# A change to a kernel

A Trainium2 kernel in raw Bass. Each change is traced through the code before it is run; then its result is given, and at the end why.

## The inputs

From the reference program:

~~~python
D_MODEL = 1024
BATCH = 1
SEQ = 1024
DEPTH = 1
MIX_W = D_MODEL
M_HEADS = 4
M_HEAD_DIM = MIX_W // (2 * M_HEADS)
M_W = M_HEADS * M_HEAD_DIM
M_CHUNK = 128
CONV_K = 5
N_GATE = 4 * M_HEADS
A_HEADS = 4
A_V_DIM = (MIX_W - M_W) // A_HEADS
A_NOPE = A_V_DIM
A_ROPE = A_NOPE // 2
A_W = A_HEADS * A_V_DIM
Q_LORA = 3 * D_MODEL // 8
KV_LORA = D_MODEL // 4
ROPE_BASE = 10000.0
Q_BLOCK = 128
N_GROUPS = 4
EXP_PER_GROUP = 8
N_EXPERTS = N_GROUPS * EXP_PER_GROUP
TOP_K = 2
D_EXPERT = D_MODEL // 2
MOE_BLOCK = 128
POS_OFFSET_MAX = 1024
LN_EPS = 1e-5
RMS_EPS = 1e-6
IN_SIZES = (M_W, M_W, M_W, M_W, N_GATE, Q_LORA, KV_LORA, A_ROPE)
N_IN = 4 * M_W + N_GATE + Q_LORA + KV_LORA + A_ROPE
kernel_name = 'hymba_mlstm_mla_hmoe_deepnorm_encoder'
_drawn_inputs = setup_inputs
def setup_inputs(seed: int = 0) -> dict:
    key = jax.random.key(seed)
    ks = iter(jax.random.split(key, 48))
    f32 = jnp.float32
    L, D = DEPTH, D_MODEL
    beta = (8.0 * DEPTH) ** -0.25
    def nrm(shape, scale):
        return scale * jax.random.normal(next(ks), shape, f32)
    x = nrm((BATCH, SEQ, D), 1.0)
    c = nrm((BATCH, D), 1.0)
    positions = (jnp.arange(SEQ, dtype=jnp.int32)[None, :]
                 + jax.random.randint(next(ks), (BATCH, 1), 0, POS_OFFSET_MAX, dtype=jnp.int32))
    fb = jnp.linspace(3.0, 6.0, M_HEADS, dtype=f32)
    zb = jnp.zeros((M_HEADS,), f32)
    gate_base = jnp.stack([zb, fb, zb, fb])
    return {
        'x': x,
        'c': c,
        'positions': positions,
        'w_ada': nrm((L, D, 6 * D), 0.5 * D ** -0.5),
        'b_ada': nrm((L, 6 * D), 0.02),
        'w_in': nrm((L, D, N_IN), D ** -0.5),
        'conv_w': nrm((L, CONV_K, 2 * M_W), CONV_K ** -0.5),
        'conv_b': nrm((L, 2 * M_W), 0.02),
        'gate_b': gate_base[None] + nrm((L, 4, M_HEADS), 0.1),
        'mh_norm_g': 1.0 + nrm((L, M_W), 0.02),
        'q_norm_g': 1.0 + nrm((L, Q_LORA), 0.02),
        'kv_norm_g': 1.0 + nrm((L, KV_LORA), 0.02),
        'w_uq': nrm((L, Q_LORA, A_HEADS * (A_NOPE + A_ROPE)), Q_LORA ** -0.5),
        'w_ukv': nrm((L, KV_LORA, A_HEADS * (A_NOPE + A_V_DIM)), KV_LORA ** -0.5),
        'attn_norm_g': 1.0 + nrm((L, A_W), 0.02),
        'w_out': nrm((L, MIX_W, D), beta * MIX_W ** -0.5),
        'ln1_g': 1.0 + nrm((L, D), 0.02),
        'ln1_b': nrm((L, D), 0.02),
        'w_rg': nrm((L, D, N_GROUPS), D ** -0.5),
        'b_rg': nrm((L, N_GROUPS), 0.01),
        'w_re': nrm((L, D, N_EXPERTS), D ** -0.5),
        'b_re': nrm((L, N_EXPERTS), 0.01),
        'w_gate': nrm((L, N_EXPERTS, D, D_EXPERT), D ** -0.5),
        'w_up': nrm((L, N_EXPERTS, D, D_EXPERT), D ** -0.5),
        'w_down': nrm((L, N_EXPERTS, D_EXPERT, D), beta * D_EXPERT ** -0.5),
        'ln2_g': 1.0 + nrm((L, D), 0.02),
        'ln2_b': nrm((L, D), 0.02),
    }
def setup_inputs(seed=0):
    import zlib
    import numpy as np
    out = dict(_drawn_inputs(seed))
    spreads = {}
    factors = {'conv_b': 8.0,
     'mh_norm_g': 22.0,
     'q_norm_g': 8.0,
     'kv_norm_g': 4.097,
     'attn_norm_g': 14.253,
     'b_rg': 8.0,
     'b_re': 5.828,
     'ln2_g': 7.73,
     'ln2_b': 7.83}
    for name, (base, spread) in spreads.items():
        noise = np.random.default_rng([zlib.crc32(name.encode()), seed]).standard_normal(out[name].shape)
        drawn = base * np.exp(spread * noise) if base else spread * noise
        out[name] = jnp.asarray(drawn.astype(out[name].dtype))
    for name, factor in factors.items():
        out[name] = (out[name] * factor).astype(out[name].dtype)
    return out
~~~

## The kernel

This version passes the check below. Parts that the changes do not touch are left out, as marked.

~~~python
from contextlib import ExitStack, contextmanager
import numpy as np
import concourse.bass as bass
from concourse import mybir
F32 = mybir.dt.float32
I32 = mybir.dt.int32
ALU = mybir.AluOpType
ACT = mybir.ActivationFunctionType
AX = mybir.AxisListType.X
P = 128
D = 1024
T = 1024
TT = T // P
KD = D // P
H = 4
HD = 128
QL, KVL, RO = 384, 256, 64
# ... lines 18 to 25 left out
ASCALE = (HD + RO) ** -0.5
BIG = 1e30
EARLY = 2 * D // 512
# ... lines 29 to 36 left out
PC = 256
# ... lines 38 to 67 left out
        self.eng, self.sem, self.n, self.off = eng, sem, 0, 0
    def link(self, ins):
        ins.then_inc(self.sem, 1)
        self.n += 1
        self.eng.wait_ge(self.sem, self.off + self.n if self.n else self.off)
# ... lines 73 to 88 left out
class Kernel:
    def __init__(self, nc, ins, out):
        self.nc, self.i, self.out = nc, ins, out
        self.ctx = ExitStack()
        self.live = []
        self.scratch_dram()
    def sb(self, name, shape, dt=F32, ctx=None):
        return (ctx or self.ctx).enter_context(self.nc.sbuf_tensor(name, shape, dt))
    def sem(self, name):
        self.live.append(self.nc.alloc_semaphore(name=name))
        return self.live[-1]
# ... lines 100 to 113 left out
            self.ps = self.ctx.enter_context(nc.psum_tensor("ps", [P, 8, 512], F32))
# ... lines 115 to 153 left out
    def c(self, at, n=P, parts=P):
        return self.cst[0:parts, at:at + n]
    def keep_clocked(self, bank, n):
        for _ in range(n):
            self.nc.tensor.matmul(self.ps[:, bank, :], self.c(C_ID), self.cst[:, 0:512], start=True, stop=True)
    def project_tokens(self):
        nc, ps, cst, mod = self.nc, self.ps, self.cst, self.mod
# ... lines 161 to 170 left out
        s_v, s_one, s_zr = self.sem("proj_dve"), self.sem("ones_col"), self.sem("zero_row_ready")
# ... lines 172 to 182 left out
        with ExitStack() as x, nc.Block() as block:
# ... lines 184 to 195 left out
            ident = self.c(C_ID)
            SH, SC = 0, 1
# ... lines 198 to 222 left out
            def _(dve):
                ch = Chain(dve, s_v)
                def normed(t):
# ... lines 226 to 236 left out
                    nc.vector.tensor_scalar(xn[:, j], xs[:, j], mv[:, 0:1], ve[:, 1:2], ALU.subtract, ALU.mult).then_inc(s_xn, 1)
                    dve.wait_ge(s_xn, t + 1)
                def turned(t):
                    dve.wait_ge(s_tr, t + 1)
                    nc.vector.tensor_copy(self.uT[:, 4:KD, t * P:(t + 1) * P], ps[:, 2 * t + 1, :].rearrange("p (k t) -> p k t", k=4)).then_inc(s_ud, 1)
# ... lines 242 to 255 left out
                def values(t, n, bank):
                    dve.wait_ge(s_g[0], n)
                    nc.vector.tensor_copy(self.vaug[:, t, :, 0:HD], ps[:, bank, :].rearrange("p (h d) -> p h d", h=H)).then_inc(s_e[0], 1)
# ... lines 259 to 291 left out
            def _(act):
# ... lines 293 to 298 left out
                def partial(i):
# ... lines 300 to 303 left out
                    nc.scalar.copy(part[:, i % 2, 0:n], ps[:, 7, 0:n]).then_inc(s_part, 1)
                def std(t):
                    act.wait_ge(s_var, t + 1)
                    nc.scalar.activation(ve[:, 1:2], ve[:, 0:1], ACT.Sqrt).then_inc(s_std, 1)
                def turned(t):
                    act.wait_ge(s_tr, t + 1)
                    nc.scalar.copy(self.uT[:, 0:4, t * P:(t + 1) * P], ps[:, 2 * t, :].rearrange("p (k t) -> p k t", k=4)).then_inc(s_ua, 1)
                def modulated(t):
                    act.wait_ge(s_tr, t + 1)
                    for k in range(4):
                        op = nc.scalar.activation(self.uT[:, k, t * P:(t + 1) * P], ps[:, 0, k * P:(k + 1) * P], ACT.Identity,
                                                  bias=modc[:, SH, k:k + 1], scale=modc[:, SC, k:k + 1])
# ... lines 316 to 319 left out
                def latents(t):
                    act.wait_ge(s_g[3], t + 1)
                    nc.scalar.copy(self.ckv[:, t, :], ps[:, 5, 0:256])
                    nc.scalar.copy(self.kr[:, t, :], ps[:, 5, 256:320]).then_inc(s_e[3], 1)
                def first_latents(t):
                    at = first_at[t][3][1]
                    nc.scalar.copy(self.ckv[:, t, CKV2:KVL], ps[:, 5, at:at + KVL - CKV2])
                    nc.scalar.copy(self.kr[:, t, :], ps[:, 5, at + KVL - CKV2:at + 208]).then_inc(s_e[3], 1)
# ... lines 328 to 354 left out
            def _(pe):
# ... lines 356 to 370 left out
                def turn(t, bank):
                    pe.wait_ge(s_xn, t + 1)
                    for k in range(KD):
                        mm = nc.tensor.transpose(ps[:, bank + k // 4, (k % 4) * P:(k % 4 + 1) * P], xn[:, t % 2, k * P:(k + 1) * P], ident)
                    mm.then_inc(s_tr, 1)
# ... lines 376 to 432 left out
    def project_channels(self, up):
        nc, ps = self.nc, self.ps
# ... lines 435 to 439 left out
        s_cw, s_v, s_pad = self.sem("conv_w_loaded"), self.sem("conv_dve"), self.sem("conv_pad")
# ... lines 441 to 461 left out
        with ExitStack() as x, nc.Block() as block:
# ... lines 463 to 487 left out
            ang, kk, tmp = rest[:, 0], rest[:, 1:3], rest[:, 3]
# ... lines 489 to 492 left out
            def _(sp):
# ... lines 494 to 525 left out
                for d in range(2):
                    at = d * (TT - 1) * P
                    sp.dma_start(self.mb0[:, d], self.md[d][:, at:at + P].partition_broadcast(P)).then_inc(self.s_mb[d][0], 16)
# ... lines 529 to 536 left out
            def _(pe):
                m_ = nc.tensor
# ... lines 539 to 560 left out
                m_.transpose(ps[0:64, 5, 0:P], ahc[:].rearrange("p d h c -> p (d h c)"), self.c(C_ID)).then_inc(s_at, 1)
# ... lines 562 to 564 left out
                m_.transpose(ps[:, 6, 0:64], mT[:], self.cst[0:64, C_ID:C_ID + 64]).then_inc(s_mc, 1)
# ... lines 566 to 573 left out
            def _(act):
# ... lines 575 to 578 left out
                a.activation(flat(nf[:]), flat(nf[:]), ACT.Exp).then_inc(s_e, 1)
                act.wait_ge(s_e, 1)
                a.activation(flat(nf[:]), flat(nf[:]), ACT.Ln, bias=1.0).then_inc(s_l, 1)
# ... lines 582 to 586 left out
                for c in range(7):
# ... lines 588 to 591 left out
                    a.copy(raw[:, j, 2:T + 2], ps[:, 2 * j:2 * j + 2, :].rearrange("p a b -> p (a b)")).then_inc(s_raw[j], 1)
# ... lines 593 to 596 left out
                a.copy(raw[:, 1, 2:T // 2 + 2], ps[:, 2, :]).then_inc(s_lraw, 1)
                act.wait_ge(s_mb, 1)
                a.activation(flat(self.emm[:]), flat(mcol[:, 0]), ACT.Exp, scale=-1.0).then_inc(s_fin, 1)
                act.wait_ge(s_f, 1)
                a.activation(flat(self.wg[:]), flat(self.wg[:]), ACT.Exp).then_inc(s_fin, 1)
                a.activation(flat(self.dec[:]), flat(self.dec[:]), ACT.Exp).then_inc(s_fin, 1)
                act.wait_ge(s_lmm, 2)
                a.copy(raw[:, 1, T // 2 + 2:T + 2], ps[:, 3, :]).then_inc(s_lraw, 1)
# ... lines 605 to 608 left out
            def _(dve):
# ... lines 610 to 612 left out
                v.memset(raw[:, :, T + 2:T + 4], 0.0).then_inc(s_pad, 1)
# ... lines 614 to 634 left out
                v.scalar_tensor_tensor(out=flat(lf[:]), in0=f, scalar=0.0, in1=flat(nf[:]), op0=ALU.min, op1=ALU.subtract).then_inc(s_lf, 1)
# ... lines 636 to 643 left out
                x1, x2, sn, cs = self.kr[:, :, 0:32], self.kr[:, :, 32:64], self.tab[:, 0], self.tab[:, 1]
# ... lines 645 to 682 left out
                def turned():
                    dve.wait_ge(s_at, 1)
                    v.tensor_copy(aT[:, 0:P], ps[0:64, 5, 0:P]).then_inc(s_atc, 1)
                    v.tensor_copy(aT[:, P:P + 1], ps[0:64, 5, P:P + 1]).then_inc(s_atc, 1)
# ... lines 687 to 695 left out
                def factors():
# ... lines 697 to 701 left out
                    for d in range(2):
                        ch.link(v.tensor_tensor(self.wg[:, d], self.acol[:, d], mend[:, d, 1], ALU.subtract))
                        op = v.tensor_tensor(self.dec[:, d], self.mext[:, d, 1:TT + 1, :], mend[:, d, 1], ALU.subtract)
# ... lines 705 to 711 left out
                turned()
# ... lines 713 to 721 left out
    def mlstm(self, up):
        nc, ps = self.nc, self.ps
        N = ("mm", "w", "a", "sc", "kt", "p", "kw", "q", "o", "cm", "h", "cn")
        S = {n: [self.sem(f"ml_{n}{d}") for d in range(2)] for n in N}
        s_mb = self.s_mb
        s_v, s_c0 = self.sem("ml_dve"), self.sem("ml_state0")
# ... lines 728 to 738 left out
        with ExitStack() as x, nc.Block() as block:
            sb = lambda n, s: self.sb(n, s, ctx=x)
            mb1, w, ab, p, q, kw = (sb(n, [P, 2, H, P]) for n in ("m_spread_odd", "W", "ab", "pT", "qs", "kw"))
# ... lines 742 to 751 left out
            cols = lambda i, d: slice(chunk(i, d) * P, (chunk(i, d) + 1) * P)
            @block.sync
            def _(sp):
                def modulation(n):
                    if n > 1:
                        sp.wait_ge(s_lp, n - 1)
                    at = EARLY * 512 + n * PC
                    sp.dma_start(w_late[n % 2], w_ada[:, :, at:at + PC]).then_inc(s_lw[n % 2], 16)
# ... lines 760 to 764 left out
                def bias(r):
                    at = EARLY * 512 + r * D
                    sp.dma_start(late_rows[r], self.i["b_ada"][at:at + D].partition_broadcast(P)).then_inc(s_lb[r], 16)
                maxima(*HALVES[2])
                maxima(*HALVES[3])
                bias(0)
# ... lines 771 to 773 left out
                for k in range(len(HALVES) - 2):
# ... lines 775 to 777 left out
                    if k % 4 == 1 and k // 4 < 3:
                        bias(k // 4 + 1)
# ... lines 780 to 785 left out
            def _(act):
                a = nc.scalar
                def decays(i, d):
# ... lines 789 to 792 left out
                    for h in range(H):
                        op = a.activation(ab[:, d, h, :], mb[i % 2][:, d, h, :], ACT.Exp, bias=self.mext[:, d, c + 1, h:h + 1], scale=-1.0)
                    op.then_inc(S["a"][d], 1)
                    act.wait_ge(S["mm"][d], i + 1)
                    for h in range(H):
                        op = a.activation(w[:, d, h, :], w[:, d, h, :], ACT.Exp, bias=self.acol[:, d, c, h:h + 1], scale=-1.0)
# ... lines 799 to 808 left out
                def kept(i, d):
# ... lines 810 to 812 left out
                    a.copy(self.hdir[:, 1 - d, chunk(i, d), :], ps[:, d, :]).then_inc(s_keep[d], 1)
# ... lines 814 to 819 left out
                for k in range(len(HALVES)):
# ... lines 821 to 825 left out
                    a.copy(part[:], ps[:, 7, 0:PC]).then_inc(s_lpc, 1)
# ... lines 827 to 830 left out
                    if k == len(HALVES) - 4:
                        a.copy(tn[:, QL + KVL:].rearrange("p (a b c) -> p a b c", a=1, b=2), self.kr2[:, 0:1]).then_inc(s_kr, 1)
# ... lines 833 to 839 left out
            def _(pe):
                t = nc.tensor
                def scores(i, d):
                    if i >= TT // 2:
                        return
                    if i > 0:
                        pe.wait_ge(S["p"][d], i)
                        pe.wait_ge(s_keep[d], i)
                    for h in range(H):
                        m = t.matmul(ps[:, d, h * P:(h + 1) * P], self.qkT[:, 4 + h, cols(i, d)], self.qkT[:, h, cols(i, d)], start=True, stop=True)
                    m.then_inc(S["sc"][d], 1)
# ... lines 851 to 906 left out
                scores(0, 0)
                key_turns(0, 0)
                scores(0, 1)
# ... lines 910 to 912 left out
                for k, (i, d) in enumerate(HALVES):
# ... lines 914 to 919 left out
                    if k + 2 < len(HALVES):
                        scores(*HALVES[k + 2])
# ... lines 922 to 924 left out
            def _(dve):
                v = nc.vector
                ch = Chain(dve, s_v)
# ... lines 928 to 989 left out
                                        ALU.mult).then_inc(s_n, 1)
                    rows(i, d)
                    state(i, d)
                    if k + 2 < len(HALVES):
                        weighted(*HALVES[k + 2])
# ... lines 995 to 1000 stand in the diff
        nc, ps = self.nc, self.ps
        s_w, s_wkv, s_gg, s_v = self.sem("w_uq_loaded"), self.s_wkv, self.s_gg, self.sem("lat_dve")
        s_n, s_kr, s_tr, s_cT = self.s_lat
        s_tre = self.sem("krT_copied")
        s_qn, s_kn, s_qr, s_va = (self.sem(n) for n in ("qn_product", "kn_product", "qr_product", "va_product"))
        s_qne, s_kne, s_qrot, s_vae, s_qrt, s_qrte = (self.sem(n) for n in ("qn_copied", "kn_copied", "qr_rotated", "va_copied", "qr_transposed", "qrT_copied"))
        self.qnT = self.sb("qnT", [P, TT + 1, H, P], ctx=at)
        self.qrT = self.sb("qrT", [P, TT + 1, 2, P], ctx=at)
        self.knT = self.sb("knT", [P, H, T], ctx=at)
        self.krT = self.sb("krT", [P, T], ctx=at)
        self.va = self.sb("va", [P, TT, H * HD], ctx=at)
        s_cen, s_sq, s_var, s_std = (self.sem(n) for n in ("mln_centred", "mln_squared", "mln_var", "mln_std"))
        NL = QL // P + KVL // P
        with ExitStack() as x, nc.Block() as block:
            wq = self.sb("w_uq", [P, QL // P, H * (HD + RO)], ctx=x)[:]
            wkv = self.wkv
            sq = self.sb("mln_sq", [P, H, HD], ctx=x)[:]
            sm = self.sb("mln_sum", [P, 2, H], ctx=x)
            by_head = lambda ap: ap.rearrange("p (h e) -> p h e", h=H)
# ... lines 1020 to 1028 stand in the diff
                sp.dma_start(wq, self.i["w_uq"].rearrange("(k p) n -> p k n", p=P)).then_inc(s_w, 16)
            @block.gpsimd
            def _(pool):
                nc.gpsimd.memset(self.qnT[:, TT:TT + 1], 0.0)
                nc.gpsimd.memset(self.qrT[:, TT:TT + 1], 0.0)
            @block.vector
            def _(dve):
                v = nc.vector
                ch = Chain(dve, s_v)
                for s in (s_kne, s_qrot):
                    dve.sem_inc(s, 1)
                def norm(t):
                    dve.wait_ge(s_tr, t)
                    ch.link(v.tensor_tensor(tn[:, 0:QL].unsqueeze(1), self.cq[:, bass.ds(t, 1), :],
                                            self.rlat[:, 0, bass.ds(t, 1)].unsqueeze(2).to_broadcast([P, 1, QL]), ALU.mult))
                    v.tensor_tensor(tn[:, QL:QL + KVL].unsqueeze(1), self.ckv[:, bass.ds(t, 1), :],
                                    self.rlat[:, 1, bass.ds(t, 1)].unsqueeze(2).to_broadcast([P, 1, KVL]), ALU.mult).then_inc(s_n, 1)
                def rotate(t):
# ... lines 1047 to 1063 stand in the diff
                    ch.link(v.tensor_scalar_mul(sm[:, 0], sm[:, 0], 1.0 / HD))
                    v.tensor_tensor(hf(t), hf(t), bc(sm[:, 0]), ALU.subtract).then_inc(s_cen, 1)
                    dve.wait_ge(s_cen, t + 1)
                def variance(t):
                    dve.wait_ge(s_sq, t + 1)
                    ch.link(v.tensor_reduce(sm[:, 1], sq, AX, ALU.add))
# ... lines 1070 to 1078 left out
                for t in range(TT):
                    if t > 0 and t + 1 < TT:
                        norm(t + 1)
                    gated(t)
                    if t + 1 < TT:
                        centred(t + 1)
# ... lines 1085 to 1090 stand in the diff
                for s in (s_qne, s_vae, s_tre, s_qrte):
                    act.sem_inc(s, 1)
                def key_tile(t):
                    act.wait_ge(s_tr, t)
                    a.copy(tn[:, QL + KVL:].rearrange("p (a b c) -> p a b c", a=1, b=2), self.kr2[:, bass.ds(t, 1)]).then_inc(s_kr, 1)
                def turned(t, j):
                    act.wait_ge(s_tr, t + 1)
                    for l in range(NL):
                        op = a.mul(cT[j][:, l, :], ps[:, l // 4, (l % 4) * P:(l % 4 + 1) * P], gg[:, l:l + 1])
# ... lines 1100 to 1111 stand in the diff
                        act.wait_ge(s_var, t)
                    a.activation(sq, hf(t), ACT.Square).then_inc(s_sq, 1)
                def std(t):
                    act.wait_ge(s_var, t + 1)
                    a.activation(sm[:, 1], sm[:, 1], ACT.Sqrt).then_inc(s_std, 1)
                a.copy(self.krT[:, 0:P], ps[:, NL // 4, (NL % 4) * P:(NL % 4 + 1) * P]).then_inc(s_tre, 1)
# ... lines 1118 to 1132 stand in the diff
                ident = self.c(C_ID)
                pe.sem_inc(s_qrt, 1)
                nq = QL // P
                def turn(t):
                    pe.wait_ge(s_n, t + 1)
                    pe.wait_ge(s_kr, t + 1)
                    pe.wait_ge(s_tre, t + 1)
                    for j in range(NL + 1):
                        m = m_.transpose(ps[:, j // 4, (j % 4) * P:(j % 4 + 1) * P], tn[:, j * P:(j + 1) * P], ident)
                    m.then_inc(s_tr, 1)
                def products1(t, j):
                    pe.wait_ge(s_cT, t + 1)
                    pe.wait_ge(s_wkv, 16)
                    pe.wait_ge(s_kne, t + 1)
                    for h in range(H):
                        for k in range(KVL // P):
                            m = m_.matmul(ps[:, 3, h * P:(h + 1) * P], wkv[:, k, h * 256:h * 256 + P], cT[j][:, nq + k, :],
                                          start=k == 0, stop=k == KVL // P - 1)
                    m.then_inc(s_kn, 1)
                    pe.wait_ge(s_vae, t + 1)
                    for k in range(KVL // P):
                        m = m_.matmul(ps[:, 5, :], cT[j][:, nq + k, :], wkv[:, k, :].rearrange("p (h e) -> p h e", h=H)[:, :, HD:],
                                      start=k == 0, stop=k == KVL // P - 1)
                    m.then_inc(s_va, 1)
                    pe.wait_ge(s_w, 16)
                    pe.wait_ge(s_qrot, t + 1)
                    for k in range(nq):
                        m = m_.matmul(ps[:, 4, 0:H * RO], cT[j][:, k, :], wq[:, k, :].rearrange("p (h e) -> p h e", h=H)[:, :, HD:],
# ... lines 1161 to 1195 stand in the diff
                sp.dma_start(self.wo[:], self.i["w_out"].rearrange("(k p) n -> p k n", p=P)).then_inc(self.s_wo, 16)
# ... lines 1197 to 1213 stand in the diff
                    m.then_inc(s_t, 1)
                def out(n, h):
                    j = h % 2
                    pe.wait_ge(s_oe, n + 1)
# ... lines 1218 to 1226 stand in the diff
                        pe.wait_ge(s_p, n + 1)
                        turn(0)
# ... lines 1229 to 1235 stand in the diff
                        out(n, 2 * g)
                        pe.wait_ge(s_ta, n + 2)
                        out(n + 1, 2 * g + 1)
# ... lines 1239 to 1250 stand in the diff
                        a.copy(pT[:, 0, 4:8, :], ps[:, 5, :].rearrange("p (k t) -> p k t", k=4)).then_inc(s_ta, 1)
                    else:
                        a.copy(pT[:, 1].rearrange("p k t -> p (k t)"), ps[:, 4:6, :].rearrange("p a b -> p (a b)")).then_inc(s_ta, 1)
# ... lines 1254 to 1275 stand in the diff
                def out(n, t, h):
                    j = h % 2
# ... lines 1278 to 1286 stand in the diff
                        n = t * H + 2 * g
                        turned(n)
                        dve.wait_ge(s_oe, n + 2)
# ... lines 1290 to 1297 stand in the diff
    def output_projection(self):
        nc, ps, mod = self.nc, self.ps, self.mod
        s_x, s_w, s_ag, s_row, s_v, s_osq, s_oms, s_ostd, s_oan = (self.sem(n) for n in (
            "x_all_loaded", "w_router_loaded", "attn_g_loaded", "ln1_rows_loaded", "op_dve", "oa_squared", "oa_var", "oa_std", "oa_normed"))
        s_ht, s_hT, s_y, s_ye = (self.sem(n) for n in ("h_half_turned", "hT_half_ready", "y_half_product", "y_half_read"))
# ... lines 1303 to 1307 left out
        with ExitStack() as x, nc.Block() as block:
            sb = lambda n, s: self.sb(n, s, ctx=x)
            x1 = sb("x1", [P, TT, D])
# ... lines 1311 to 1326 left out
            def _(sp):
                sp.dma_start(ag[:], self.i["attn_norm_g"].partition_broadcast(P)).then_inc(s_ag, 16)
                sp.dma_start(x1[:], self.i["x"].rearrange("(t p) d -> p t d", p=P)).then_inc(s_x, 16)
# ... lines 1330 to 1336 left out
                for t in range(TT):
                    sp.wait_ge(s_x1, t + 1)
                    sp.dma_start(x1_t[t], x1[:, t, :]).then_inc(s_x1st, 16)
# ... lines 1340 to 1346 left out
            def _(act):
                a = nc.scalar
                def squared(t):
                    if t > 0:
                        act.wait_ge(s_osq, t)
                    a.activation(sqh[:], self.oa[:, t, :], ACT.Square, accum_out=ro[:, t:t + 1]).then_inc(s_osq, 1)
                def turned(t):
                    for half in range(2):
                        act.wait_ge(s_ht, 2 * t + half + 1)
                        if t > 1:
                            act.wait_ge(s_y, 2 * (t - 1))
                        a.copy(hT[:, t % 2, 4 * half:4 * half + 4, :].rearrange("p k t -> p (k t)"), ps[:, half, :]).then_inc(s_hT, 1)
# ... lines 1359 to 1364 left out
                def u2_turned(t):
                    for half in range(2):
# ... lines 1367 to 1369 left out
                        a.copy(uT[:, 4 * half:4 * half + 4].rearrange("p k t -> p (k t)"), ps[:, 4 + half, :]).then_inc(s_uT, 1)
                def logits(t):
                    act.wait_ge(s_l, t + 1)
                    a.copy(self.lg[:, t, :], ps[:, 6, 0:NG + E]).then_inc(s_le, 1)
                squared(0)
                act.wait_ge(s_oms, 1)
                a.activation(ro[:, 0:1], ro[:, 0:1], ACT.Sqrt).then_inc(s_ostd, 1)
                turned(0)
                for t in range(1, TT):
                    squared(t)
                act.wait_ge(s_oms, 2)
                a.activation(ro[:, 1:TT], ro[:, 1:TT], ACT.Sqrt).then_inc(s_ostd, 1)
                for t in range(TT):
                    if t + 1 < TT:
                        turned(t + 1)
# ... lines 1385 to 1394 left out
            def _(pe):
                m_ = nc.tensor
                ident = self.c(C_ID)
                def turn(t):
                    for half, rows in enumerate((self.hm, self.oa)):
                        if half:
                            if t == 0:
                                self.keep_clocked(7, 4)
                            pe.wait_ge(s_oan, t + 1)
                        if t > 0:
                            pe.wait_ge(s_hT, 2 * (t - 1) + half + 1)
                        for k in range(4):
                            m = m_.transpose(ps[:, half, k * P:(k + 1) * P], rows[:, t, k * P:(k + 1) * P], ident)
                        m.then_inc(s_ht, 1)
                def products(t, half):
                    if t > 0:
                        pe.wait_ge(s_ye, 2 * (t - 1) + half + 1)
                    for k in range(KD):
                        if half == 0 and k % 4 == 0:
                            pe.wait_ge(s_hT, 2 * t + k // 4 + 1)
                        m = m_.matmul(ps[:, 2 + half, :], hT[:, t % 2, k, :], wo[:, k, half * 512:half * 512 + 512], start=k == 0, stop=k == KD - 1)
                    m.then_inc(s_y, 1)
                def u2_turn(t):
                    for half in range(2):
# ... lines 1419 to 1421 left out
                        for k in range(4 * half, 4 * half + 4):
                            m = m_.transpose(ps[:, 4 + half, (k % 4) * P:(k % 4 + 1) * P], u2[:, t % 2, k * P:(k + 1) * P], ident)
                        m.then_inc(s_ut, 1)
                def logits(t):
# ... lines 1426 to 1429 left out
                    for k in range(KD):
                        if k % 4 == 0:
                            pe.wait_ge(s_uT, 2 * t + k // 4 + 1)
                        m = m_.matmul(ps[:, 6, 0:NG + E], uT[:, k, :], wr[:, k, :], start=k == 0, stop=k == KD - 1)
                    m.then_inc(s_l, 1)
                turn(0)
                pe.wait_ge(self.s_wo, 16)
                for t in range(TT):
                    products(t, 0)
                    if t + 1 < TT:
                        turn(t + 1)
# ... lines 1441 to 1446 left out
                self.keep_clocked(7, 8)
# ... lines 1448 to 1450 left out
            def _(dve):
                v = nc.vector
                ch = Chain(dve, s_v)
# ... lines 1454 to 1469 left out
                def gained(src, gain):
                    ch.link(v.scalar_tensor_tensor(out=z[:], in0=src, scalar=mv[:, 0:1], in1=gain, op0=ALU.subtract, op1=ALU.mult))
# ... lines 1472 to 1474 left out
                for t in range(TT):
                    for half in range(2):
                        cs = slice(half * 512, half * 512 + 512)
                        dve.wait_ge(s_y, 2 * t + half + 1)
                        v.tensor_tensor(z[:, cs], ps[:, 2 + half, :], mod[:, 2, cs], ALU.mult).then_inc(s_ye, 1)
                        dve.wait_ge(s_ye, 2 * t + half + 1)
                        ch.link(v.scalar_tensor_tensor(out=z[:, cs], in0=x1[:, t, cs], scalar=ALPHA, in1=z[:, cs], op0=ALU.mult, op1=ALU.add))
                        ch.link(v.bn_stats(st[:, half, :], z[:, cs]))
# ... lines 1483 to 1486 left out
                    v.scalar_tensor_tensor(out=x1[:, t, :], in0=z[:], scalar=ve[:, 0, 1:2], in1=b1[:], op0=ALU.mult, op1=ALU.add).then_inc(s_x1, 1)
                    dve.wait_ge(s_x1, t + 1)
                    for half in range(2):
                        ch.link(v.bn_stats(st[:, half, :], x1[:, t, half * 512:half * 512 + 512]))
                    factors(1, s_v2, s_s2, t)
                    gained(x1[:, t, :], mod[:, 4, :])
# ... lines 1493 to 1495 left out
                    for half in range(2):
                        ks = slice(4 * half, 4 * half + 4)
# ... lines 1498 to 1500 left out
    def experts(self):
        nc, ps, ctx = self.nc, self.ps, self.ctx
        s_v, s_d, s_e, s_d2, s_e2, s_A, s_rank, s_cols, s_rows, s_tbl = (self.sem(n) for n in (
# ... lines 1504 to 1523 left out
        s_cv, s_var, s_std, s_o, s_st = (self.sem(n) for n in ("cb_dve", "varC", "stdC", "out_ready", "out_stored"))
# ... lines 1525 to 1527 left out
        with ExitStack() as x, nc.Block() as block:
# ... lines 1529 to 1572 left out
            x1 = wg[:].rearrange("p a k f -> p (a k f)").rearrange("p (t d) -> p t d", t=TT)
# ... lines 1574 to 1580 left out
            entry = lambda eng, row, b, hi: eng.value_load(tbl[0:1, row, bass.ds(b, 1)], min_val=0, max_val=hi)
            @block.sync
            def _(sp):
# ... lines 1584 to 1587 left out
                for j, (src, dst) in enumerate(((wg_d, wg), (wu_d, wu), (wd_d, wd))):
                    sp.dma_start(dst[:, 1], src[bass.ds(first, 1)].rearrange("a p k f -> p (a k) f")).then_inc(s_w[j], 16)
                sp.wait_ge(s_tbl, 7)
                n = count(sp)
                with turns(sp, n) as b:
# ... lines 1593 to 1595 left out
                    sp.dma_start(lwg[:], wg_d[bass.ds(le, 1)].rearrange("a p k f -> p (a k) f")).then_inc(s_lgu, 16)
                    sp.dma_start(lwu[:], wu_d[bass.ds(le, 1)].rearrange("a p k f -> p (a k) f")).then_inc(s_lgu, 16)
                    sp.wait_ge(s_lY, b + 1)
                    sp.dma_start(lwd[:], wd_d[bass.ds(le, 1)].rearrange("a p k f -> p (a k) f")).then_inc(s_ld, 16)
                    new = entry(sp, 3, b, 1)
                    with sp.If(new > 0):
# ... lines 1602 to 1604 left out
                        for j, (src, dst) in enumerate(((wg_d, wg), (wu_d, wu), (wd_d, wd))):
# ... lines 1606 to 1608 left out
                            sp.dma_start(dst[:, bass.ds(buf, 1)].rearrange("p a k f -> p (a k) f"),
                                         src[bass.ds(e, 1)].rearrange("a p k f -> p (a k) f")).then_inc(s_w[j], 16)
                sp.wait_ge(s_G, n + 1)
                for t in range(TT):
                    sp.dma_start(x1[:, t], self.x1d[t * P:(t + 1) * P, :]).then_inc(s_x1[t], 16)
# ... lines 1614 to 1617 left out
                for t in range(TT):
                    sp.wait_ge(s_o, t + 1)
# ... lines 1620 to 1670 left out
            def _(pe):
                m_ = nc.tensor
                ident = self.c(C_ID)
                def turn():
                    for k in range(KD):
                        m = m_.transpose(ps[:, k // 4, (k % 4) * P:(k % 4 + 1) * P], xg[:, k * P:(k + 1) * P], ident)
                    m.then_inc(s_xt, 1)
# ... lines 1678 to 1684 left out
                m_.matmul(ps[:, 1, 0:TT * E], self.c(C_ONE), Af, start=True, stop=True).then_inc(s_rank, 1)
# ... lines 1686 to 1797 left out
            def _(act):
                a = nc.scalar
                ident = self.c(C_ID)
                a.mul(al[:], ident, ALPHA).then_inc(s_al, 1)
                act.wait_ge(s_d, 1)
                a.activation(gx[:, 1], gx[:, 1], ACT.Exp).then_inc(s_e, 1)
                act.wait_ge(s_d2, 1)
                a.activation(eg[:], eg[:], ACT.Exp).then_inc(s_e2, 1)
# ... lines 1806 to 1809 left out
                a.copy(xT[:].rearrange("p k t -> p (k t)"), ps[:, 0:2, :].rearrange("p a b -> p (a b)")).then_inc(s_xT, 1)
                act.wait_ge(s_lxt, 1)
                a.copy(xlT[:].rearrange("p k t -> p (k t)"), ps[:, 7, 0:KD * LC]).then_inc(s_lxT, 1)
                with turns(act, n) as b:
# ... lines 1814 to 1817 left out
                    a.copy(xT[:].rearrange("p k t -> p (k t)"), ps[:, 0:2, :].rearrange("p a b -> p (a b)")).then_inc(s_xT, 1)
# ... lines 1819 to 1822 left out
                    a.copy(xlT[:].rearrange("p k t -> p (k t)"), ps[:, 0, 0:KD * LC]).then_inc(s_lxT, 1)
                def diagonals(t):
                    if t > 1:
                        act.wait_ge(s_sum, t - 1)
                    for k in range(2):
                        a.mul(dg[:, t % 2, k, :], ident, self.wts[:, k, t:t + 1]).then_inc(s_dg, 1)
# ... lines 1829 to 1835 left out
            def _(dve):
# ... lines 1837 to 1849 left out
                v.tensor_tensor(gx[:, 1], g4, b3(gm[:], NG), ALU.subtract).then_inc(s_d, 1)
# ... lines 1851 to 1862 left out
                v.tensor_tensor(eg[:], mk[:, 1], mk[:, 0], ALU.subtract).then_inc(s_d2, 1)
# ... lines 1864 to 1938 left out
                for at, j in ((0, 0), (6, 1), (1, 2), (3, 3), (2, 4)):
                    v.tensor_copy(tbl[:, at], row(j)).then_inc(s_tbl, 1)
# ... lines 1941 to 1969 left out
                for t in range(TT):
# ... lines 1971 to 1977 left out
                    v.scalar_tensor_tensor(out=z[:, t], in0=rows, scalar=mv[:, 0:1], in1=self.g2[:], op0=ALU.subtract, op1=ALU.mult).then_inc(s_read, 1)
# ... lines 1979 to 1981 left out
                    v.scalar_tensor_tensor(out=z[:, t], in0=z[:, t], scalar=ve[:, j, 1:2], in1=self.b2[:], op0=ALU.mult, op1=ALU.add).then_inc(s_o, 1)
# ... lines 1983 to 1999 left out
~~~

## The check

Each version is built for the chip and then run in the instruction-level simulator with its race detector on. The run must end, and the outputs must be finite and agree with the reference within bounds. A version can fail by a data race, a semaphore race, a deadlock, NaN or inf, wrong values, a read of memory that it has not written, or a refusal by the build. The simulator fills memory that was never written with NaN and refuses most reads of bytes that still belong to an earlier tile.

## Change 1, to the kernel above

~~~diff
--- before.py
+++ after.py
@@ -995,6 +995,10 @@
                 modulated(len(HALVES) - 1)
     def attention(self):
         with ExitStack() as at:
+            self.qs, self.qrs = self.sb("qs_tile", [P, H, P], ctx=at), self.sb("qrs_tile", [P, 2, P], ctx=at)
+            self.pb = self.sb("probs", [P, 2, T], ctx=at)
+            self.mx, self.nm, self.rs = (self.sb(n, [P, 2], ctx=at) for n in ("mx", "nm", "rs"))
+            self.s_q, self.s_S, self.s_nm, self.s_p = (self.sem(n) for n in ("q_tile", "pair_scores", "neg_max", "probs"))
             self.latent_projections(at)
             self.attend()
     def latent_projections(self, at):
@@ -1020,9 +1024,11 @@
             hf, hb, hm = (lambda t: by_head(self.hdir[:, 0, t, :])), (lambda t: by_head(self.hdir[:, 1, t, :])), (lambda t: by_head(self.hm[:, t, :]))
             bc = lambda ap: ap.unsqueeze(2).to_broadcast([P, H, HD])
             gg = self.lat_g
+            qn_bank = lambda t: {TT - 2: 7, TT - 1: 5}.get(t, 2)
             tn = self.lat_tile
             cT = [self.latT0, self.sb("latT_odd", [P, NL, P], ctx=x)]
-            qr = self.sb("qr_tile", [P, H, RO], ctx=x)
+            qr = self.sb("qr_tile", [P, 2, H, RO], ctx=x)
+            qr_of = lambda t: qr[:, t % 2]
             tmp = self.sb("qr_tmp", [P, H, 32], ctx=x)
             @block.sync
             def _(sp):
@@ -1047,17 +1053,18 @@
                     dve.wait_ge(s_kn, t + 1)
                     v.tensor_copy(self.knT[:, :, bass.ds(t * P, P)], ps[:, 3, :].rearrange("p (h t) -> p h t", h=H)).then_inc(s_kne, 1)
                     dve.wait_ge(s_qr, t + 1)
-                    dve.wait_ge(s_qrt, t + 1)
+                    if t > 1:
+                        dve.wait_ge(s_qrt, t)
                     pq = ps[:, 4, 0:H * RO].rearrange("p (h e) -> p h e", h=H)
                     x1, x2 = pq[:, :, 0:32], pq[:, :, 32:64]
                     sn = self.tab[:, 0, bass.ds(t, 1), :].to_broadcast([P, H, 32])
                     cs = self.tab[:, 1, bass.ds(t, 1), :].to_broadcast([P, H, 32])
-                    ch.link(v.tensor_tensor(qr[:, :, 0:32], x1, cs, ALU.mult))
+                    ch.link(v.tensor_tensor(qr_of(t)[:, :, 0:32], x1, cs, ALU.mult))
                     ch.link(v.tensor_tensor(tmp[:], x2, sn, ALU.mult))
-                    ch.link(v.tensor_tensor(qr[:, :, 0:32], qr[:, :, 0:32], tmp[:], ALU.subtract))
-                    ch.link(v.tensor_tensor(qr[:, :, 32:64], x2, cs, ALU.mult))
+                    ch.link(v.tensor_tensor(qr_of(t)[:, :, 0:32], qr_of(t)[:, :, 0:32], tmp[:], ALU.subtract))
+                    ch.link(v.tensor_tensor(qr_of(t)[:, :, 32:64], x2, cs, ALU.mult))
                     ch.link(v.tensor_tensor(tmp[:], x1, sn, ALU.mult))
-                    v.tensor_tensor(qr[:, :, 32:64], qr[:, :, 32:64], tmp[:], ALU.add).then_inc(s_qrot, 1)
+                    v.tensor_tensor(qr_of(t)[:, :, 32:64], qr_of(t)[:, :, 32:64], tmp[:], ALU.add).then_inc(s_qrot, 1)
                 def centred(t):
                     ch.link(v.tensor_tensor(hf(t), hf(t), hb(t), ALU.add))
                     ch.link(v.tensor_reduce(sm[:, 0], hf(t), AX, ALU.add))
@@ -1085,6 +1092,9 @@
                     rotate(t)
                     if t + 1 < TT:
                         variance(t + 1)
+                dve.wait_ge(self.s_S, 1)
+                self.maximum(ch, 0)
+                self.maximum(ch, 1)
             @block.scalar
             def _(act):
                 a = nc.scalar
@@ -1100,12 +1110,17 @@
                     op.then_inc(s_cT, 1)
                     a.copy(self.krT[:, bass.ds(t * P, P)], ps[:, NL // 4, (NL % 4) * P:(NL % 4 + 1) * P]).then_inc(s_tre, 1)
                 def copies(t):
+                    values(t)
+                    queries(t)
+                def values(t):
                     act.wait_ge(s_va, t + 1)
                     a.copy(self.va[:, bass.ds(t, 1), :], ps[:, 5, :].rearrange("p (a n) -> p a n", a=1)).then_inc(s_vae, 1)
+                def queries(t):
                     act.wait_ge(s_qn, t + 1)
-                    a.copy(self.qnT[:, bass.ds(t, 1)], ps[:, 2, :].rearrange("p (a h t) -> p a h t", a=1, h=H)).then_inc(s_qne, 1)
+                    a.copy(self.qnT[:, bass.ds(t, 1)], ps[:, qn_bank(t), :].rearrange("p (a h t) -> p a h t", a=1, h=H)).then_inc(s_qne, 1)
                     act.wait_ge(s_qrt, t + 2)
-                    a.copy(self.qrT[:, bass.ds(t, 1)], ps[:, 6, 0:2 * P].rearrange("p (a b t) -> p a b t", a=1, b=2)).then_inc(s_qrte, 1)
+                    at = (t == TT - 1) * 2 * P
+                    a.copy(self.qrT[:, bass.ds(t, 1)], ps[:, 6, at:at + 2 * P].rearrange("p (a b t) -> p a b t", a=1, b=2)).then_inc(s_qrte, 1)
                 def squared(t):
                     act.wait_ge(s_cen, t + 1)
                     if t > 0:
@@ -1118,15 +1133,24 @@
                 key_tile(1)
                 squared(0)
                 std(0)
-                for t in range(TT):
-                    if t + 1 < TT:
-                        if t > 0:
-                            key_tile(t + 1)
-                        turned(t + 1, (t + 1) % 2)
-                        squared(t + 1)
-                    copies(t)
-                    if t + 1 < TT:
-                        std(t + 1)
+                for t in range(TT - 1):
+                    if t > 0:
+                        key_tile(t + 1)
+                    turned(t + 1, (t + 1) % 2)
+                    squared(t + 1)
+                    if t < TT - 2:
+                        copies(t)
+                    else:
+                        values(t)
+                    std(t + 1)
+                    if t == 0:
+                        a.copy(self.qs[:], self.qnT[:, 0])
+                        a.copy(self.qrs[:], self.qrT[:, 0]).then_inc(self.s_q, 1)
+                values(TT - 1)
+                self.exponent(act, 0, 0)
+                self.exponent(act, 1, 1)
+                queries(TT - 2)
+                queries(TT - 1)
             @block.tensor
             def _(pe):
                 m_ = nc.tensor
@@ -1161,35 +1185,63 @@
                                       start=k == 0, stop=k == nq - 1)
                     m.then_inc(s_qr, 1)
                 def products2(t, j):
-                    pe.wait_ge(s_qne, t + 1)
+                    if t < TT - 1:
+                        pe.wait_ge(s_qne, t + 1)
+                    else:
+                        pe.wait_ge(s_vae, TT + 1)
                     for h in range(H):
                         for k in range(nq):
-                            m = m_.matmul(ps[:, 2, h * P:(h + 1) * P], wq[:, k, h * 192:h * 192 + P], cT[j][:, k, :],
+                            m = m_.matmul(ps[:, qn_bank(t), h * P:(h + 1) * P], wq[:, k, h * 192:h * 192 + P], cT[j][:, k, :],
                                           start=k == 0, stop=k == nq - 1)
                     m.then_inc(s_qn, 1)
                     pe.wait_ge(s_qrot, t + 2)
-                    pe.wait_ge(s_qrte, t + 1)
+                    pe.wait_ge(s_qrte, t + 1 if t < TT - 1 else t)
+                    at = (t == TT - 1) * 2 * P
                     for pair in range(2):
-                        m = m_.transpose(ps[:, 6, pair * P:(pair + 1) * P], qr[:, 2 * pair:2 * pair + 2, :].rearrange("p h e -> p (h e)"), ident)
+                        m = m_.transpose(ps[:, 6, at + pair * P:at + (pair + 1) * P], qr_of(t)[:, 2 * pair:2 * pair + 2, :].rearrange("p h e -> p (h e)"), ident)
                     m.then_inc(s_qrt, 1)
-                for t in range(TT):
+                for t in range(TT - 2):
                     products1(t, t % 2)
-                    if t + 1 < TT:
-                        turn(t + 1)
+                    turn(t + 1)
                     products2(t, t % 2)
+                products1(TT - 2, 0)
+                turn(TT - 1)
+                products1(TT - 1, 1)
+                pe.wait_ge(s_kne, TT + 1)
+                pe.wait_ge(s_tre, TT)
+                pe.wait_ge(s_qne, TT - 1)
+                pe.wait_ge(self.s_q, 1)
+                self.pair_scores(0)
+                products2(TT - 2, 0)
+                products2(TT - 1, 1)
                 self.keep_clocked(7, 1)
+    def pair_scores(self, g):
+        ps, m_ = self.ps, self.nc.tensor
+        for j in range(2):
+            for half in range(2):
+                sl = slice(half * 512, half * 512 + 512)
+                m_.matmul(ps[:, 2 * j + half, :], self.qs[:, 2 * g + j, :], self.knT[:, 2 * g + j, sl], start=True, stop=False)
+        for half in range(2):
+            sl = slice(half * 512, half * 512 + 512)
+            for j in range(2):
+                lo = RO * j
+                m = m_.matmul(ps[:, 2 * j + half, :], self.qrs[lo:lo + RO, g, :], self.krT[lo:lo + RO, sl], start=False, stop=True)
+        m.then_inc(self.s_S, 1)
+    def maximum(self, ch, j):
+        v = self.nc.vector
+        ch.link(v.tensor_reduce(self.mx[:, j:j + 1], self.ps[:, 2 * j:2 * j + 2, :].rearrange("p a b -> p (a b)"), AX, ALU.max))
+        v.tensor_scalar_mul(self.nm[:, j:j + 1], self.mx[:, j:j + 1], -ASCALE).then_inc(self.s_nm, 1)
+    def exponent(self, act, n, j):
+        act.wait_ge(self.s_nm, n + 1)
+        self.nc.scalar.activation(self.pb[:, j, :], self.ps[:, 2 * j:2 * j + 2, :].rearrange("p a b -> p (a b)"), ACT.Exp,
+                                  bias=self.nm[:, j:j + 1], scale=ASCALE, accum_out=self.rs[:, j:j + 1]).then_inc(self.s_p, 1)
     def attend(self):
         nc, ps = self.nc, self.ps
-        s_q, s_S, s_nm, s_p, s_t, s_td, s_ta, s_o, s_oe, s_v = (self.sem(n) for n in (
-            "q_tile", "pair_scores", "neg_max", "probs", "probs_turned", "pT_dve", "pT_act", "attn_out", "attn_copied", "att_dve"))
+        s_q, s_S, s_nm, s_p = self.s_q, self.s_S, self.s_nm, self.s_p
+        s_t, s_td, s_ta, s_o, s_oe, s_v = (self.sem(n) for n in ("probs_turned", "pT_dve", "pT_act", "attn_out", "attn_copied", "att_dve"))
         with ExitStack() as x, nc.Block() as block:
-            qs = self.sb("qs_tile", [P, H, P], ctx=x)
-            qrs = self.sb("qrs_tile", [P, 2, P], ctx=x)
-            pb = self.sb("probs", [P, 2, T], ctx=x)
+            qs, qrs, pb, nm, rs = self.qs, self.qrs, self.pb, self.nm, self.rs
             pT = self.sb("probsT", [P, 2, TT, P], ctx=x)
-            mx = self.sb("mx", [P, 2], ctx=x)
-            nm = self.sb("nm", [P, 2], ctx=x)
-            rs = self.sb("rs", [P, 2], ctx=x)
             ri = self.sb("ri", [P, 2], ctx=x)
             @block.sync
             def _(sp):
@@ -1197,17 +1249,6 @@
             @block.tensor
             def _(pe):
                 m_ = nc.tensor
-                def scores(g):
-                    for j in range(2):
-                        for half in range(2):
-                            sl = slice(half * 512, half * 512 + 512)
-                            m_.matmul(ps[:, 2 * j + half, :], qs[:, 2 * g + j, :], self.knT[:, 2 * g + j, sl], start=True, stop=False)
-                    for half in range(2):
-                        sl = slice(half * 512, half * 512 + 512)
-                        for j in range(2):
-                            lo = RO * j
-                            m = m_.matmul(ps[:, 2 * j + half, :], qrs[lo:lo + RO, g, :], self.krT[lo:lo + RO, sl], start=False, stop=True)
-                    m.then_inc(s_S, 1)
                 def turn(j):
                     for k in range(TT):
                         m = m_.transpose(ps[:, 4 + k // 4, (k % 4) * P:(k % 4 + 1) * P], pb[:, j, k * P:(k + 1) * P], self.c(C_ID))
@@ -1218,9 +1259,6 @@
                     for k in range(TT):
                         m = m_.matmul(ps[:, 6 + j, 0:HD], pT[:, j, k, :], self.va[:, k, h * HD:(h + 1) * HD], start=k == 0, stop=k == TT - 1)
                     m.then_inc(s_o, 1)
-                pe.wait_ge(s_q, 1)
-                scores(0)
-                self.keep_clocked(6, 2)
                 with pe.Fori(0, TT) as t:
                     for g in range(2):
                         n = t * H + 2 * g
@@ -1229,7 +1267,7 @@
                         if g == 1:
                             pe.wait_ge(s_q, t + 2)
                         pe.wait_ge(s_p, n + 2)
-                        scores(1 - g)
+                        self.pair_scores(1 - g)
                         pe.wait_ge(s_td, t * 2 + g + 1)
                         pe.wait_ge(s_ta, n + 1)
                         turn(1)
@@ -1239,12 +1277,6 @@
             @block.scalar
             def _(act):
                 a = nc.scalar
-                a.copy(qs[:], self.qnT[:, 0])
-                a.copy(qrs[:], self.qrT[:, 0]).then_inc(s_q, 1)
-                def exponent(n, j):
-                    act.wait_ge(s_nm, n + 1)
-                    a.activation(pb[:, j, :], ps[:, 2 * j:2 * j + 2, :].rearrange("p a b -> p (a b)"), ACT.Exp,
-                                 bias=nm[:, j:j + 1], scale=ASCALE, accum_out=rs[:, j:j + 1]).then_inc(s_p, 1)
                 def turned(n, j):
                     act.wait_ge(s_t, n + 1)
                     if j == 0:
@@ -1254,22 +1286,19 @@
                 with act.Fori(0, TT) as t:
                     for g in range(2):
                         n = t * H + 2 * g
-                        exponent(n, 0)
-                        exponent(n + 1, 1)
                         turned(n, 0)
                         if g == 0:
                             act.wait_ge(s_S, t * 2 + 2)
                             a.copy(qs[:], self.qnT[:, bass.ds(t + 1, 1)].rearrange("p a h t -> p (a h) t"))
                             a.copy(qrs[:], self.qrT[:, bass.ds(t + 1, 1)].rearrange("p a h t -> p (a h) t")).then_inc(s_q, 1)
                         turned(n + 1, 1)
+                        self.exponent(act, n + 2, 0)
+                        self.exponent(act, n + 3, 1)
             @block.vector
             def _(dve):
                 v = nc.vector
                 ch = Chain(dve, s_v)
                 dve.sem_inc(s_oe, 2)
-                def maximum(j):
-                    ch.link(v.tensor_reduce(mx[:, j:j + 1], ps[:, 2 * j:2 * j + 2, :].rearrange("p a b -> p (a b)"), AX, ALU.max))
-                    v.tensor_scalar_mul(nm[:, j:j + 1], mx[:, j:j + 1], -ASCALE).then_inc(s_nm, 1)
                 def turned(n):
                     dve.wait_ge(s_t, n + 1)
                     v.tensor_copy(pT[:, 0, 0:4, :], ps[:, 4, :].rearrange("p (k t) -> p k t", k=4)).then_inc(s_td, 1)
@@ -1278,9 +1307,6 @@
                     dve.wait_ge(s_o, n + 1)
                     v.tensor_scalar(self.oa[:, bass.ds(t, 1), h * HD:(h + 1) * HD], ps[:, 6 + j, 0:HD].unsqueeze(1), ri[:, j:j + 1], None,
                                     ALU.mult).then_inc(s_oe, 1)
-                dve.wait_ge(s_S, 1)
-                maximum(0)
-                maximum(1)
                 with dve.Fori(0, TT) as t:
                     ch.enter(t, 3 * 2)
                     for g in range(2):
@@ -1290,8 +1316,8 @@
                         dve.wait_ge(s_p, n + 2)
                         ch.link(v.reciprocal(ri[:], rs[:]))
                         dve.wait_ge(s_S, t * 2 + g + 2)
-                        maximum(0)
-                        maximum(1)
+                        self.maximum(ch, 0)
+                        self.maximum(ch, 1)
                         out(n, t, 2 * g)
                         out(n + 1, t, 2 * g + 1)
                     ch.leave(TT)
~~~

### Trace

1. The diff, hunk by hunk.
   - `attention`: allocates `qs`, `qrs`, `pb`, `mx`, `nm`, `rs` and four semaphores before both stages.
   - Definitions: `qn_bank` gives tile 6 bank 7, tile 7 bank 5 and the rest bank 2. `qr` gets two slots by `t % 2`.
   - `rotate`: waits `s_qrt >= t` for t > 1 and writes `qr_of(t)`.
   - DVE tail: waits `s_S >= 1`, then two maxima over banks 0-1 and 2-3.
   - ACT: `copies` splits into `values` and `queries`; tile 7's rotary part is read from bank 6, columns 256-511. The loop now ends at t = 6, `qs`/`qrs` are copied in trip 0, and the two exponents precede `queries(6)` and `queries(7)`.
   - PE: products for tiles 6 and 7 are reordered around `pair_scores(0)`; new waits are added; `keep_clocked(7, 1)` stays last.
   - `attend`: the first scores, maxima and exponents leave; in the loop the exponents move to the end of each g as n+2 and n+3.

2. Slots of `qr`. `s_qrt` starts at 1, so the transposes of tile t bring it to t+2. Slot `t % 2` was last read by tile t-2, which brings it to t. `dve.wait_ge(s_qrt, t)` therefore fits: t = 2 needs 2, t = 7 needs 7, and 7 is tile 5's transpose, the last one in the PE loop `range(TT - 2)`. The slot reuse is covered.

3. Can the tail deadlock?
   - PE `products1(6)` needs `s_cT` 7, `s_kne` 7, `s_vae` 7 and `s_qrot` 7, all from tiles up to 6 or 5.
   - `turn(7)` needs `s_n` 8, `s_kr` 8 and `s_tre` 8. `norm(7)` opens DVE trip 6, `key_tile(7)` opens ACT trip 6, and `turned(6)` gives `s_tre` 8.
   - `products1(7)` needs `s_kne` 8 and `s_qrot` 8 from `rotate(6)`, which needs only `products1(6)` and `s_qrt` 6. It also needs `s_vae` 8 from `values(6)`.
   - `std(7)` needs `variance(7)`, which waits for `s_sq` 8, already issued by ACT.
   - `values(7)`, `rotate(7)`, scores, maxima and exponents then follow. No printed wait closes a cycle.

4. Banks 0-3 before `pair_scores(0)`.
   - `s_kne` starts at 1, so 9 means tile 7's keys have left bank 3. `s_qne` 7 means `queries(5)` has left bank 2.
   - `pe.wait_ge(s_tre, TT)` looks one short: initial 1, the tile 0 copy makes 2, and tile 7's `krT` copy makes 9, while the wait is for 8.
   - Is that copy unordered? ACT issues `squared(7)` after it. DVE waits `s_sq >= 8` in `variance(7)` before `rotate(7)`, whose increment makes `s_kne` 9. With ACT strictly FIFO, the copy is ordered through DVE. The short count is harmless.

5. `qs` and `qrs` in ACT trip 0. `queries(0)` writes `self.qnT` tile 0 with `.then_inc(s_qne, 1)` and `self.qrT` tile 0 with `.then_inc(s_qrte, 1)`.
   - `std(1)` follows, then `a.copy(self.qs[:], self.qnT[:, 0])`. The waits between are `s_qrt >= 2` and `s_var >= 2`. PE's transpose waited only for `s_qrte` 1, the initial value, and `variance(1)` waits for `squared(1)`, which precedes `queries(0)`.
   - Neither covers the writes just made. Formerly a block boundary stood between them.
   - The Trainium skill's VectorE page warns that a same-engine read after write needs a semaphore, and cites a ScalarE accumulator case; an intervening op removed the fault in its DVE measurements. Elsewhere this kernel waits on its own ACT semaphore, as in `act.wait_ge(s_e, 1)`. There are intervening ACT operations here, so this is a probable race by the detector rather than a certain wrong value.

6. Bank 5 for tile 7. Its old reader is `values(7)`, making `s_vae` 9, and `products2(7)` waits `pe.wait_ge(s_vae, TT + 1)` = 9. That reuse closes on the count.

7. Bank 6. Tile 6's transposes go to columns 0-255 after `s_qrte` 7. Tile 7's go to columns 256-511, also after only `s_qrte` 7 (`t` for the last tile).
   - `queries(6)` reads columns 0-255 once `s_qrt` is 8, while PE may write the other half for `s_qrt` 9. The bytes are disjoint but bank and quadrants are shared.
   - The PSUM page of the Trainium skill says such a TensorE write and ScalarE read collide even on disjoint columns. No wait separates them. ACT's long exponents may keep them apart in time, but nothing orders them.

8. Bank 7. Tile 6's queries are produced by `products2(6)` into `ps[:, qn_bank(t), ...]`, bank 7, giving `s_qn` 8 - 1 = 7 (no initial increment).
   - The reader is `queries(6)`: `act.wait_ge(s_qn, t + 1)`, then `ps[:, qn_bank(t), :]`, all 512 columns.
   - PE then runs `products2(7)`, whose waits are `s_vae` 9, `s_qrot` 9 and `s_qrte` 7. Next comes the unchanged `self.keep_clocked(7, 1)`, a matmul into `self.ps[:, bank, :]` with bank 7 and `start=True`: the whole bank that `queries(6)` reads.
   - Is there a wait for `s_qne` 8? PE's last wait on it is `pe.wait_ge(s_qne, TT - 1)`, value 7, meaning `queries(5)`. `s_qne` 8 is awaited nowhere on PE. `s_vae` 9 comes from `values(7)`, which ACT issues before the exponents and `queries(6)`.
   - So the read and the overwrite are unordered. ACT must first pass `exponent(1, 1)`, which waits for two 1024-column maxima, while PE has only 24 matmuls and four transposes before the filler. The overwrite will likely land first, and `qnT` tile 6 would also hold filler products. The unsynchronised pair exists on every schedule.

9. Attend loop. `s_S` is 1 on entry, then 17 in total; DVE's last wait is 7*2+1+2 = 17. ACT's last exponent has n+3 = 33, waiting `s_nm` 34, and DVE gives 2 + 32 = 34. A middle trip, n = 12: `turned(12, 0)` waits `s_t` 13 before `pb[:, 0]` is rewritten. DVE's reciprocal reads `rs` before issuing the maximum that releases the next exponent. The final exponents use zeroed tile 8, hence finite. This part holds.

10. Space and operands. The latent stage grows by about 12 KiB per partition, and its total cannot be formed from the printed lines. The new reads of PSUM are by ACT and DVE, which is legal, and `qs`, `pb` and `nm` are written before their first use.

11. Weighing. The build and the waits appear sound, so the run should reach the tail of the latent stage. The strongest fault is the full-bank overwrite of bank 7 by `keep_clocked(7, 1)` with no wait for `queries(6)`. The bank 6 sharing and the trip 0 ACT read after write point to the same class. Wrong values would be a consequence, but the race detector should report first. The forecast is a data race.

Verdict before the run: it fails with a data race (chance of passing: 4 in 100).

### Result

The version failed with a data race.

~~~text
RaceCondition: Single-core race (core 0)
READ(qnT) without proper synchronization with prior op WRITE(qnT) which is Activation instruction #323, but this READ is only synchronized with Activation instructions through #321.
Prior Instruction I-3150 : ACT TensorCopy wait:S[qn_product]>=1 out=[dt.float32@qnT_set:[[4608, 128], [1, 512]]] in=[dt.float32@ps_set+1024:[[4096, 128], [1, 512]]]  update:S[qn_copied]++1
Current Instruction I-3155 : ACT TensorCopy out=[dt.float32@qs_tile_set:[[512, 128], [1, 512]]] in=[dt.float32@qnT_set:[[4608, 128], [1, 512]]] 
~~~

## Trying a fix

Step 5 found it: I-3150, `queries(0)`, writes `qnT` tile 0, and I-3155 copies it to `qs_tile` synchronized only through #321, not #323. ACT must await `s_qne` 2 and `s_qrte` 2. Steps 7 and 8 need their own cures: another bank and a full `s_qne` count; `s_tre` becomes 9.

~~~diff
--- before.py
+++ after.py
@@ -1026,4 +1026,5 @@
             gg = self.lat_g
             qn_bank = lambda t: {TT - 2: 7, TT - 1: 5}.get(t, 2)
+            qr_bank = lambda t: 4 if t == TT - 1 else 6
             tn = self.lat_tile
             cT = [self.latT0, self.sb("latT_odd", [P, NL, P], ctx=x)]
@@ -1120,6 +1121,5 @@
                     a.copy(self.qnT[:, bass.ds(t, 1)], ps[:, qn_bank(t), :].rearrange("p (a h t) -> p a h t", a=1, h=H)).then_inc(s_qne, 1)
                     act.wait_ge(s_qrt, t + 2)
-                    at = (t == TT - 1) * 2 * P
-                    a.copy(self.qrT[:, bass.ds(t, 1)], ps[:, 6, at:at + 2 * P].rearrange("p (a b t) -> p a b t", a=1, b=2)).then_inc(s_qrte, 1)
+                    a.copy(self.qrT[:, bass.ds(t, 1)], ps[:, qr_bank(t), 0:2 * P].rearrange("p (a b t) -> p a b t", a=1, b=2)).then_inc(s_qrte, 1)
                 def squared(t):
                     act.wait_ge(s_cen, t + 1)
@@ -1145,4 +1145,6 @@
                     std(t + 1)
                     if t == 0:
+                        act.wait_ge(s_qne, 2)
+                        act.wait_ge(s_qrte, 2)
                         a.copy(self.qs[:], self.qnT[:, 0])
                         a.copy(self.qrs[:], self.qrT[:, 0]).then_inc(self.s_q, 1)
@@ -1197,7 +1199,6 @@
                     pe.wait_ge(s_qrot, t + 2)
                     pe.wait_ge(s_qrte, t + 1 if t < TT - 1 else t)
-                    at = (t == TT - 1) * 2 * P
                     for pair in range(2):
-                        m = m_.transpose(ps[:, 6, at + pair * P:at + (pair + 1) * P], qr_of(t)[:, 2 * pair:2 * pair + 2, :].rearrange("p h e -> p (h e)"), ident)
+                        m = m_.transpose(ps[:, qr_bank(t), pair * P:(pair + 1) * P], qr_of(t)[:, 2 * pair:2 * pair + 2, :].rearrange("p h e -> p (h e)"), ident)
                     m.then_inc(s_qrt, 1)
                 for t in range(TT - 2):
@@ -1209,5 +1210,5 @@
                 products1(TT - 1, 1)
                 pe.wait_ge(s_kne, TT + 1)
-                pe.wait_ge(s_tre, TT)
+                pe.wait_ge(s_tre, TT + 1)
                 pe.wait_ge(s_qne, TT - 1)
                 pe.wait_ge(self.s_q, 1)
@@ -1215,4 +1216,5 @@
                 products2(TT - 2, 0)
                 products2(TT - 1, 1)
+                pe.wait_ge(s_qne, TT + 1)
                 self.keep_clocked(7, 1)
     def pair_scores(self, g):
~~~

ACT's waits cover both tile 0 copies. Bank 4 is free for tile 7's transposes, because `s_qrot` 9 follows `rotate(7)`'s reads of it. `s_qne` 9 is the initial 1 plus eight copies, so the filler follows `queries(6)`, and `queries(7)` needs nothing after that wait. `s_tre` 9 comes in ACT trip 6, before any score is needed. The remaining risk is in left-out lines: the chain's `enter` and semaphore lifetimes across the two stages. Chance of passing: 82 in 100.

The patched version passed the check.

The pass confirms that the patched version is ordered for the detector; it was not run on a chip. The two ACT waits cure the reported race and keep the early scores. The bank 4, `s_tre` and filler hunks were not tested alone. `s_qne` 9 orders more than the filler needs: 8 already means that `queries(6)` has left bank 7, so the filler's overlap with `queries(7)` is given up.

## Why change 1 failed

The rule comes from the message: issue order on ACT does not count as completion, so a read there, with no explicit drain or block boundary between, needs a wait that is ordered after the completion of the write it depends on, whether on that write's own increment or on one that follows it. In the passing kernel the copies to `qs` and `qrs` stood in `attend`'s own `nc.Block()`, after the latent block had ended; that boundary likely protected them.

On a chip the harm is unclear. The Trainium skill's VectorE page demands a semaphore and measured a stale ScalarE accumulator read, but one intervening DVE op removed the DVE fault. Here the `qrT` copy and the Sqrt stand between write and read.

The trace in hindsight. The outcome was forecast rightly, with another cause ranked first. Step 5 holds the reported fault exactly ("Neither covers the writes just made"), but calls it "a probable race". Step 11 is false in "The strongest fault is the full-bank overwrite of bank 7": the unwaited `qnT` read equally lacks an order, comes in trip 0, and is what the detector reported. Its "The build and the waits appear sound" is false about the waits, since steps 5, 7 and 8 had each named a missing one, and the read that the message names stands in trip 0, before the tail that the step expected the run to reach.

Step 8 names the wrong line as PE's last wait on `s_qne`: `products2(TT - 2, 0)` waits on it again after the scores, for the same value 7, so the conclusion stands. The patched version has neither further fault: the filler waits for `s_qne` 9, and `qr_bank` moves tile 7's transposes to bank 4, whose reader `rotate(7)` is covered by `s_qrot` 9. Neither was reported, so whether each alone fails was not run. Step 4 argued that the short `s_tre` count is harmless; the patched version waits for 9.

To carry over. When copies move from a later block to directly behind their producers on the same engine, check that each read is preceded by an explicit drain or by a wait that the producers' completion is ordered before, either on their own increments or on later ones that imply them, and rank such a gap by when it is met in the program.
